# A change to a kernel

A Trainium2 kernel in raw Bass. Each change is traced through the code before it is run; then its result is given, and at the end why.

## The inputs

From the reference program:

~~~python
D_MODEL = 1024
BATCH = 1
SEQ = 512
DEPTH = 1
D_MIX = D_MODEL
D_ATTN = D_MIX // 2
D_LRU = D_MIX - D_ATTN
HEAD_DIM = 64
N_ATTN_HEADS = D_ATTN // HEAD_DIM
N_LRU_BLOCKS = 8
LRU_BLOCK = D_LRU // N_LRU_BLOCKS
CONV_WIDTH = 4
LRU_C = 8.0
Q_BLOCK = 128
N_GROUPS = 4
EXPERTS_PER_GROUP = 4
N_EXPERTS = N_GROUPS * EXPERTS_PER_GROUP
TOP_K_IN_GROUP = 2
D_EXPERT = D_MODEL // 2
LN_EPS = 1e-5
RMS_EPS = 1e-6
NEG_INF = -1e30
DEEPNORM_ALPHA = (2.0 * DEPTH) ** 0.25
DEEPNORM_BETA = (8.0 * DEPTH) ** -0.25
D_IN = 3 * D_ATTN + N_ATTN_HEADS + 2 * D_LRU
_first_inputs = first_inputs
_narrow_inputs = first_inputs
GRID_W = 64
CTX_LEN = 256
NA_HEADS = 8
NA_WIN_R = 8
NA_WIN_C = 16
GQA_HEADS = 8
GQA_KV_HEADS = 2
ROPE_THETA = 10000.0
N_EXPERTS_2 = 32
TOP_K = 4
D_FF = D_MODEL
SWIGLU_LIMIT = 7.0
SWIGLU_ALPHA = 1.702
EXPERT_BLOCK = 128
NORM_EPS = 1e-6
NA_WIDTH = NA_HEADS * HEAD_DIM
GQA_WIDTH = GQA_HEADS * HEAD_DIM
GQA_KV_WIDTH = GQA_KV_HEADS * HEAD_DIM
def setup_inputs(seed=0):
    out = dict(first_inputs(seed))
    for name, value in second_inputs(seed + 1).items():
        if name != "x":
            out[name + "_2"] = value
    return out
def setup_inputs(seed=0):
    import zlib
    import numpy as np
    out = dict(_drawn_inputs(seed))
    spreads = {}
    factors = {'ctx_2': 6.953,
     'c_ctx_2': 2.818,
     'b_mod_2': 8.0,
     'g_pre_mix_2': 8.0,
     'g_post_mix_2': 8.0,
     'g_pre_ffn_2': 8.0,
     'g_post_ffn_2': 28.038,
     'rpb_2': 51.382,
     'g_qnorm_2': 8.0,
     'g_knorm_2': 8.0,
     'b_router_2': 47.466,
     'b_gu_2': 43.319,
     'b_dn_2': 64.0}
    for name, (base, spread) in spreads.items():
        noise = np.random.default_rng([zlib.crc32(name.encode()), seed]).standard_normal(out[name].shape)
        drawn = base * np.exp(spread * noise) if base else spread * noise
        out[name] = __import__('jax').numpy.asarray(drawn.astype(out[name].dtype))
    for name, factor in factors.items():
        out[name] = (out[name] * factor).astype(out[name].dtype)
    return out
~~~

## The kernel

This version passes the check below. Parts that the changes do not touch are left out, as marked.

~~~python
from collections import namedtuple
from contextlib import ExitStack, contextmanager
import concourse.bass as bass
from concourse import mybir
F32 = mybir.dt.float32
F32R = mybir.dt.float32r
I32 = mybir.dt.int32
U32 = mybir.dt.uint32
ALU = mybir.AluOpType
ACT = mybir.ActivationFunctionType
AX = mybir.AxisListType
P = 128
D = 1024
KD = D // P
T = 512
TT = T // P
CTX = 256
# ... lines 18 to 22 left out
NEG = -1e30
SLOTS = 6
HI_SLOTS = 3
AHEAD = 2
CHUNK = 2048
# ... lines 28 to 39 left out
    def link(ins):
        count[0] += 1
        ins.then_inc(sem, 1)
        eng.wait_ge(sem, count[0])
# ... lines 44 to 46 left out
    before = nc.snapshot_sems()
# ... lines 48 to 55 left out
def pieces(slots, split):
    size = CHUNK // split
    return [t[:, i * size:(i + 1) * size] for t in slots for i in range(split)]
def stream_sems(nc, ctx, prefix, k, used=None, after=None, offset=0, more_hi=(), slots=SLOTS, split=1):
    s = Parts()
    s.hi_made = nc.alloc_semaphore(name=f"{prefix}_hi_made")
    s.lo_made = nc.alloc_semaphore(name=f"{prefix}_lo_made")
    s.chunk_used = used if used is not None else nc.alloc_semaphore(name=(f"{prefix}_chunk_used"))
    s.after, s.offset, s.ahead, s.ahead_landed = after, offset, 0, ()
    s.raw = pieces([k.ring[:, i, :] for i in range(slots)], split)
    s.lo = pieces([k.ring_lo[:, i, :] for i in range(slots)], split)
    s.hi = pieces([k.hi_ring[:, i, :] for i in range(HI_SLOTS)] + list(more_hi), split)
# ... lines 68 to 71 left out
def load_chunk(sp, k, s, src, c, per=0, j=0):
# ... lines 73 to 97 left out
def make_hi(act, k, s, c, per=0, j=0, whole=False):
    landed(act, s, c, per, j)
    if whole:
        act.wait_ge(s.hi_made, per * j + c)
        act.sem_inc(s.hi_made, 1)
        return
    if per or c >= len(s.hi):
        act.wait_ge(s.chunk_used, used_by(s, c - len(s.hi), per, j))
    act.activation(s.hi[c % len(s.hi)], s.raw[c % len(s.raw)], ACT.Copy).then_inc(s.hi_made, 1)
def make_lo(dve, k, s, c, per=0, j=0, whole=False):
    dve.wait_ge(s.hi_made, per * j + c + 1)
    if whole:
        dve.wait_ge(s.lo_made, per * j + c)
        dve.sem_inc(s.lo_made, 1)
        return
    dve.tensor_tensor(s.lo[c % len(s.lo)], s.raw[c % len(s.raw)], s.hi[c % len(s.hi)].bitcast(F32),
                      ALU.subtract).then_inc(s.lo_made, 1)
def chunk_halves(pe, k, s, c, width, per=0, j=0):
    pe.wait_ge(s.lo_made, per * j + c + 1)
    hi = s.hi[c % len(s.hi)].rearrange("p (a b) -> p a b", b=width)
    lo = s.lo[c % len(s.lo)].rearrange("p (a b) -> p a b", b=width)
    return hi, lo
NBIAS = 6 * KD
# ... lines 121 to 150 left out
        total = KD * len(jobs)
        first = total - 2 * (len(slots) - early)
# ... lines 153 to 226 left out
    after = [sum(o[0] <= n for o in outs) for n in range(len(chunks))]
# ... lines 228 to 231 left out
    total, part = ([at[:, c + KD * i:c + KD * i + KD] for i in range(2)] for c in (96, 112))
# ... lines 233 to 235 left out
    turned, bias_turned = k.psum[:, 0, 0:nrows], k.psum[:, 1, 0:2 * NBIAS]
# ... lines 237 to 245 left out
        ss = stream_sems(nc, ctx, "in1s", k, used=s.multiplied, after=after)
# ... lines 247 to 326 left out
            def turn_x(i):
                for t in range(TT):
                    ins = pe.transpose(k.psum[:, TURN[i], t * P:(t + 1) * P], xn[:, t, i * P:(i + 1) * P], k.ident[:])
                ins.then_inc(s.turned, 1)
# ... lines 331 to 570 left out
def column_chunk(w, first, width=256):
# ... lines 572 to 601 left out
        e, y, y2, log, turned = (small[:, 32 * i:32 * i + 32] for i in range(5))
# ... lines 603 to 810 left out
def attend(nc, k, name, spec, probs, turned, make, first=(), ahead=()):
# ... lines 812 to 814 left out
    hi, lo = turned
# ... lines 816 to 837 left out
    logits = k.psum[:, 0:4, :].rearrange("p (b a) n -> p b (a n)", b=2)
    with stage(nc) as ctx:
        s = sems(nc, ctx, name, "scored", "biased", "max_ready", "exp_done", "inverted", "scaled", "turned", "rounded",
                 "split", "mixed", "out_hi", "out_lo")
        hooks = make(nc, ctx)
        neg_max, total, inverse = k.small[:, 0:2], k.small[:, 8:12], k.small[:, 16:20]
# ... lines 844 to 950 left out
        def _(dve):
# ... lines 952 to 954 left out
            def find_max(u):
                h, t = u // TILES, u % TILES
                dve.wait_ge(s.scored, u + 1)
                if spec.bias is not None:
                    part, bias = spec.bias(logits[:, u % 2, :], h, t)
# ... lines 960 to 999 left out
def forgetting_attention(nc, k, a, q, kf, v, o, fixed, mod_rows, bias_rows, following, raw):
# ... lines 1001 to 1005 left out
    probs, turned = probabilities(k)
    spec = Parts()
    spec.n = lambda t: (t + 1) * P
    spec.splits, spec.bias, spec.late = False, None, {}
    def products(h, t):
        n = (t + 1) * P
        cols, last = slice(0, n), slice(n - P, n)
# ... lines 1013 to 1024 left out
    def make(nc, ctx):
# ... lines 1026 to 1032 left out
        def sync(sp):
# ... lines 1034 to 1046 left out
            for b in range(4):
                row, half = (2, 2, 6, 6)[b], slice(512 * (b % 2), 512 * (b % 2) + 512)
# ... lines 1049 to 1132 left out
def block_one_mixer(nc, k, a):
# ... lines 1134 to 1142 left out
    arena = k.arena
# ... lines 1144 to 1147 left out
    def area(first, n, cols, dtype=F32):
        t = (k.arena if dtype is F32 else k.arena_r)[:, first:first + n * cols]
        return t.rearrange("p (a b) -> p a b", a=n)
    xn = area(0, TT, D)
# ... lines 1152 to 1165 left out
    for first, kind, put in ((gate0, "F", lambda h: put_f(xb, 2 * h, 3)), (gate0 + DA, "F", lambda h: put_f(gb, 2 * h)),
                             (0, "F", lambda h: put_f(q, 2 * h, scale=HD ** -0.5)), (DA, "F", lambda h: put_f(kf, 2 * h)),
                             (2 * DA, "T", lambda h: put_t(v, 256 * h))):
# ... lines 1169 to 1180 left out
    fixed.ident, fixed.causal = tail[:, 1792:1792 + P], tail[:, 1920:1920 + P]
# ... lines 1182 to 1186 left out
    raw, lower = ([t[:, c:c + CHUNK] for c in (4096, 6144, 10240, 0)] for t in (k.arena, k.arena_r))
# ... lines 1188 to 1190 left out
    mixed = [[x[:, j, :] for x in (b1, b2) for j in range(4)] for b1, b2 in ((o_hi, lru_hi), (o_lo, lru_lo))]
# ... lines 1192 to 1204 left out
def wide(ap, axis, n):
    ap = ap.unsqueeze(axis)
    shape = list(ap.shape)
    shape[axis] = n
    return ap.broadcast_to(shape)
def router_weights(k, width):
    return k.rows[:, 1, 0:KD * width].rearrange("p (k n) -> p k n", k=KD)
def router_bias(k, width):
    return k.rows[:, 1, KD * width:KD * width + width]
def row_chunk(w, c):
    return w[256 * c:256 * c + 256, :].rearrange("(k p) n -> p k n", p=P)
def project_and_normalise(nc, k, name, first, mixed, weights, tmp, upper, lower, last, rows, routers, xn, u):
    W = sum(ws.shape[1] for ws, _ in routers)
    router, bias = router_weights(k, W), router_bias(k, W)
    at = k.small
    inv1, root1, inv2, root2 = (at[:, 64 + 4 * i:68 + 4 * i] for i in range(4))
    squares1, squares2 = at[:, 80:84], at[:, 84:88]
# ... lines 1222 to 1232 stand in the diff
        def _(sp):
            if first:
                sp.dma_start(k.pair[0:4 * KD, 0, 0:P], first.columns[1]).then_inc(s.columns, 16)
            if last is not None:
                sp.dma_start(raw[3].rearrange("p (a b) -> p a b", a=last.shape[1]), last).then_inc(s.last, 16)
# ... lines 1238 to 1240 left out
            for ws, bs in routers:
# ... lines 1242 to 1244 left out
                sp.dma_start(bias[:, c:c + n], bs.partition_broadcast(P)).then_inc(s.router, 16)
# ... lines 1246 to 1253 stand in the diff
            def multiply_branches(t):
                if t >= 1:
                    pe.wait_ge(s.part, t)
                for kk in range(KD):
                    c, j, b = kk // 2, kk % 2, kk // 4
                    if t == 0:
                        if j == 0:
                            pe.wait_ge(s.w_lo, c + 1)
                        pe.wait_ge(s.m_lo, kk + 1)
# ... lines 1263 to 1273 left out
            def sum_squares():
                pe.wait_ge(s.columns, 16)
                pe.transpose(k.psum[:, 7, 0:4 * KD], k.pair[0:4 * KD, 0, 0:P], k.ident[0:4 * KD, 0:4 * KD])
                pe.wait_ge(s.b_summed, 4)
# ... lines 1278 to 1413 left out
        def _(dve):
# ... lines 1415 to 1481 left out
            if first:
# ... lines 1483 to 1490 left out
                for b, sq in enumerate(first.squares):
                    dve.wait_ge(s.b_squared, b + 1)
                    dve.tensor_tensor(sq[:, 0:2, :], sq[:, 0:2, :], sq[:, 2:4, :], ALU.add).then_inc(s.b_summed, 1)
                    dve.wait_ge(s.b_summed, 2 * b + 1)
                    dve.tensor_tensor(sq[:, 0, :], sq[:, 0, :], sq[:, 1, :], ALU.add).then_inc(s.b_summed, 1)
                dve.wait_ge(s.summed, 1)
                link(dve.tensor_scalar(branch_inv, k.psum[:, 6, 0:2 * TT], 1.0 / DA, 1e-6, ALU.mult, ALU.add))
                dve.reciprocal(branch_inv, branch_inv).then_inc(s.b_inverted, 1)
                dve.wait_ge(s.b_rooted, 1)
            for c in range(lower, 4):
                if c >= upper:
                    dve.wait_ge(s.w_hi, c - upper + 1)
                dve.tensor_tensor(lo[c], raw[c], hi[c].bitcast(F32), ALU.subtract).then_inc(s.w_lo, 1)
# ... lines 1504 to 1515 left out
def route(nc, k, name, experts, top, groups, m):
    E, G = experts, groups
    W = E + G
    Q = TT * top
    R = k.route
    NI = R.max_items + 1
    R.ahead_landed = [nc.alloc_semaphore(name=f"{name}_ahead{i}") for i in range(chunks_ahead(m))]
    R.y_ready = nc.alloc_semaphore(name=f"{name}_y_ready")
# ... lines 1524 to 1535 stand in the diff
            n = 1
            for x in shape:
                n *= x
            ap = (k.arena_r if rounded else k.arena)[:, ROUTE_AT + at[0]:ROUTE_AT + at[0] + n]
            at[0] += n
            if len(shape) == 1:
                return ap
# ... lines 1543 to 1549 stand in the diff
        total, shifted = take(TT), take(TT, top)
        count_i, padded_i, padded, upto, start, passed = (take(E) for _ in range(6))
        expert, first_slot, far = take(1), take(1), take(1)
        pos, spread = take(TT * E), take(top, TT * E)
        posf, pos_i, slot_i, item_i, slot_f, item_f, place, token = (take(Q) for _ in range(8))
        at[0] += at[0] % 2
# ... lines 1556 to 1570 stand in the diff
            if con is not None:
                sp.dma_start(con.rows, con.src).then_inc(s.con_landed, 16)
            if biased:
                b_up = m.bias[0]
                for t in range(TT):
                    sp.dma_start(b_down[32 * t:32 * t + m.experts], m.bias[1]).then_inc(s.bias_landed, 16)
                sp.wait_ge(s.logits, 1)
                for half in range(2):
                    sp.dma_start(k.rows[32 * half:32 * half + m.experts].rearrange("p a d -> p (a d)"), b_up
# ... lines 1580 to 1587 stand in the diff
                    sp.wait_ge(s.y_made, t + 1)
                    sp.dma_start(m.y[t * P:(t + 1) * P, :], first_y[t]).then_inc(R.y_ready, 16)
        @block.gpsimd
        def _(pool):
            pool.tensor_scalar(first_slot, k.token[:, 0:1], float(P), None, ALU.mult)
            pool.tensor_scalar(far, k.token[:, 0:1], float(BEYOND), None, ALU.add)
            for r in range(top):
                ins = pool.tensor_scalar(token[:, r * TT:(r + 1) * TT], k.token[:],
                                         float((0 if biased else r * T) - BEYOND), None, ALU.add)
            ins.then_inc(s.ready, 1)
            pool.memset(xg, 0.0)
            if biased:
                pool.memset(bias_hl.bitcast(F32), 0.0)
                for sel in sel_up:
                    ins = pool.memset(sel.bitcast(F32), 0.0)
                ins.then_inc(s.bias_zero, 1)
                pool.wait_ge(s.weighed, 1)
                for r in range(top):
                    pool.tensor_tensor(shares[r], chosen[:, r], wide(R.weight[:, :, r], 2, E), ALU.mult).then_inc(s.comb, 1)
                for r in range(1, top):
                    pool.wait_ge(s.comb, top + r - 1)
                    pool.tensor_tensor(k.comb[:] if r == top - 1 else shares[0], shares[0], shares[r],
                                       ALU.add).then_inc(s.comb, 1)
                weight = R.weight[:, :, 0:top].rearrange("p t r -> p r t")
                by_rank = lambda part: part.rearrange("p (r t) -> p r t", r=top)
                pool.tensor_copy(by_rank(w_part[:, 0]), weight).then_inc(s.parted, 1)
                pool.wait_ge(s.parted, 1)
                pool.tensor_tensor(by_rank(w_part[:, 1]), weight, by_rank(w_part[:, 0]).bitcast(F32),
                                   ALU.subtract).then_inc(s.parted, 1)
            pool.wait_ge(s.placed, 1)
# ... lines 1618 to 1626 stand in the diff
            pe.wait_ge(s.chosen, 1)
            pe.matmul(k.psum[:, RANKS, 0:(TT + 1) * E], before, picked.rearrange("p t e -> p (t e)"), start=True, stop=False)
            for t in range(TT):
                ins = pe.matmul(k.psum[:, RANKS, (t + 1) * E:(TT + 1) * E], ones, wide(picked[:, t, :], 1, TT - t),
# ... lines 1631 to 1633 left out
            pe.matmul(k.psum[:, ROW, 0:NI], expert.broadcast_to([P, P]), k.ident[:, 0:NI], start=True,
                      stop=True).then_inc(s.expert_row, 1)
            def first_rows(t):
                for hf in range(2):
                    rows = slice(32 * t, 32 * t + m.experts)
                    ins = pe.matmul(k.psum[:, 2 * (t % 2) + hf, :], comb_t[rows], b_down[rows, 512 * hf:512 * hf + 512],
                                    start=True, stop=True)
                ins.then_inc(s.summed, 1)
            if biased:
                pe.wait_ge(s.comb, 2 * top - 1)
# ... lines 1644 to 1653 stand in the diff
                    q = r * TT + t
                    if t == TT - 1:
                        pe.wait_ge(s.slot_hot, r + 1)
# ... lines 1657 to 1662 stand in the diff
                first_rows(3)
                pe.wait_ge(s.weighted, 1)
                for q in range(Q):
                    ins = pe.matmul(k.psum[:, TURNED, 0:2 * NI], slot_hot[:, q, :], weighted[:, q, :], start=q == 0, stop=q == Q - 1)
                ins.then_inc(s.shared, 1)
            if con is not None:
                for t in range(TC):
                    pe.wait_ge(s.con_scaled, t + 1)
                    for kk in range(KD):
# ... lines 1672 to 1677 stand in the diff
            act.activation(ones, k.ones[:], ACT.Copy).then_inc(s.halves, 1)
# ... lines 1679 to 1695 stand in the diff
                act.activation(bias_hl[0:64, :], bias_raw, ACT.Copy).then_inc(s.bias_hi, 1)
                act.wait_ge(s.comb_turned, 1)
# ... lines 1698 to 1703 stand in the diff
                    act.activation(first_y[t], k.psum[:, first:first + 2, :].rearrange("p b n -> p (b n)"),
                                   ACT.Copy).then_inc(s.y_made, 1)
            if con is not None:
                act.wait_ge(s.con_ready, 1)
                act.activation(con.rstd, con.inv, ACT.Sqrt).then_inc(s.con_root, 1)
                act.wait_ge(s.con_root, 1)
                for t in range(TC):
                    act.activation(con.rows[:, t, :], con.rows[:, t, :], ACT.Copy,
                                   scale=con.rstd[:, t:t + 1]).then_inc(s.con_scaled, 1)
                act.wait_ge(s.con_turned, 1)
# ... lines 1714 to 1747 stand in the diff
            link(ins)
# ... lines 1749 to 1755 left out
            some = [chosen[:, r].rearrange("p t e -> p (t e)") for r in range(top)]
            if top == 4:
                link(dve.tensor_tensor(pairs, chosen[:, 0:2].rearrange("p r t e -> p r (t e)"),
                                       chosen[:, 2:4].rearrange("p r t e -> p r (t e)"), ALU.add))
# ... lines 1760 to 1775 stand in the diff
            link(dve.tensor_scalar(padded_i.bitcast(I32), count_i.bitcast(I32), 2 * SKIP - P, None, ALU.bitwise_and))
            link(dve.tensor_copy(padded, padded_i.bitcast(I32)))
            link(dve.tensor_tensor_scan(upto, k.ones[:, 0:E], padded, 0.0, ALU.mult, ALU.add))
            dve.tensor_tensor(start, upto, padded, ALU.subtract)
            link(dve.tensor_scalar(passed[:, 0:E - 1], upto[:, 0:E - 1], first_slot, None, ALU.is_le))
            dve.tensor_reduce(expert, passed[:, 0:E - 1], AX.X, ALU.add).then_inc(s.expert, 1)
            rank = k.psum[:, RANKS, 0:TT * E].rearrange("p (t e) -> p t e", t=TT)
# ... lines 1783 to 1788 stand in the diff
            dve.tensor_copy(slot_f, slot_i.bitcast(I32)).then_inc(s.placed, 1)
            link(dve.tensor_copy(item_f, item_i.bitcast(I32)))
            dve.tensor_tensor(place, token, slot_f, ALU.subtract)
            link(dve.tensor_tensor(item_hot, wide(k.iota[:, 0:NI], 1, Q), wide(item_f, 2, NI), ALU.is_equal))
            dve.tensor_tensor(placed, item_hot, wide(place, 2, NI), ALU.mult)
            for r in range(top):
                q = slice(r * TT, r * TT + TT - 1)
                dve.tensor_tensor(slot_hot[:, q, :], wide(k.iota[:], 1, TT - 1), wide(slot_f[:, q], 2, P),
                                  ALU.is_equal).then_inc(s.slots, 1)
            dve.tensor_scalar(R.last[:], upto[:, E - 1:E], 1.0 / P, -1.0, ALU.mult, ALU.add)
            if con is not None:
                dve.wait_ge(s.con_squared, TC)
                link(dve.tensor_scalar(con.inv, con.squares, 1.0 / D, 1e-6, ALU.mult, ALU.add))
# ... lines 1802 to 1826 stand in the diff
    return k.arena_r[:, at:at + 2 * D], [k.arena_r[:, at + 2 * D + P * i:at + 2 * D + P * i + P] for i in range(2)], first_y
def chunks_ahead(m):
    return min(SLOTS * m.split, 2 * KD * m.width * m.split // CHUNK)
def up_chunks(m, e, part):
    w, first = part
# ... lines 1832 to 1837 left out
def experts(nc, k, name, m, ending):
    R = k.route
# ... lines 1840 to 1848 left out
    biased = m.bias is not None
    at = [0]
    def take(n, rounded=False, rows=P):
        at[0] += n
        return (k.arena_r if rounded else k.arena)[0:rows, at[0] - n:at[0]]
    def tiles(n, rounded=False):
        return take(n * P, rounded).rearrange("p (k n) -> p k n", k=n)
    xg = take(D)
    xw = [tiles(KD) for _ in range(2)] if WHOLE else None
    x_hi, x_lo = [tiles(KD, True) for _ in range(2)], [tiles(KD, True) for _ in range(2)]
# ... lines 1859 to 1875 left out
    with stage(nc) as ctx:
# ... lines 1877 to 1879 left out
        ss = stream_sems(nc, ctx, name, k, offset=FIRST, more_hi=more_hi, split=SPLIT)
        ss.ahead, ss.ahead_landed = chunks_ahead(m), R.ahead_landed
# ... lines 1882 to 1948 left out
        def _(pe):
            n = pe.value_load(R.last[0:1, 0:1], min_val=0, max_val=R.max_items - 1) + 1
            def turn_x(j, first=False):
                pe.wait_ge(R.gathered, 16 * j + 16)
                if not first:
                    pe.wait_ge(s.h_lo, j - 1)
                    pe.wait_ge(s.x_lo, j)
                for kk in range(KD):
                    ins = pe.transpose(k.psum[:, TB + kk // 4, (kk % 4) * P:(kk % 4 + 1) * P],
                                       xg[:, kk * P:(kk + 1) * P], k.ident[:])
                ins.then_inc(s.x_turned, 1)
# ... lines 1960 to 1966 left out
            def up(p, half, c0, per, j, before=None):
                for i in range(KD // KPC):
# ... lines 1969 to 1977 left out
                    for kk in range(KPC):
                        kd = KPC * i + kk
                        for b in range(BANKS):
                            out = k.psum[:, UP + BANKS * half + b, :]
                            cols = slice(512 * b, 512 * b + 512)
                            if c in WHOLE:
                                raw = ss.raw[c % SLOTS].rearrange("p (a b) -> p a b", b=m.width)[:, kk, cols]
# ... lines 1985 to 1989 left out
            def down(j, c0, per, jj):
                pe.wait_ge(s.h_lo, jj)
                for q in range(nB):
# ... lines 1993 to 1995 left out
                    for kk in range(KPD):
                        kf = KPD * q + kk
                        for hf in range(2):
                            ins = split3(pe, k.psum[:, YB + hf, :], (h_hi[:, kf, :], h_lo[:, kf, :]),
# ... lines 2000 to 2006 stand in the diff
            for kk in range(KD):
                ins = pe.transpose(k.psum[:, TB + kk // 4, (kk % 4) * P:(kk % 4 + 1) * P],
                                   xg[:, kk * P:(kk + 1) * P], k.ident[:])
            ins.then_inc(s.x_turned, 1)
            up(0, 1, nA, 0, 0)
            with pe.Fori(0, PAIRS) as i:
                for p in (1, 2):
                    j = 2 * i + p
                    with pe.If(j < n):
                        pe.wait_ge(s.x_lo, j + 1)
# ... lines 2017 to 2028 left out
        def _(act):
            n = act.value_load(R.last[0:1, 0:1], min_val=0, max_val=R.max_items - 1) + 1
            def read_x(j, p, free=True):
                act.wait_ge(s.x_turned, j + 1)
                if free:
                    act.wait_ge(s.x_lo, j)
                part, banks = turned_banks(x_hi[p], KD)
                act.activation(part, banks, ACT.Copy).then_inc(s.x_hi, 1)
                if WHOLE:
                    part, banks = turned_banks(xw[p], KD)
                    act.activation(part, banks, ACT.Copy).then_inc(s.x_whole, 1)
# ... lines 2040 to 2052 left out
                act.activation(part, banks, ACT.Copy).then_inc(s.h_hi, 1)
            def put_y(j):
# ... lines 2055 to 2063 stand in the diff
                if c == nA - 1:
                    read_x(1, 1)
# ... lines 2066 to 2093 left out
        def _(dve):
# ... lines 2095 to 2098 left out
            def lo_x(j, p):
                dve.wait_ge(s.x_hi, j + 1)
                if WHOLE:
                    dve.wait_ge(s.x_whole, j + 1)
                part, banks = turned_banks(x_lo[p], KD)
                dve.tensor_tensor(part, banks, turned_banks(x_hi[p], KD)[0].bitcast(F32), ALU.subtract).then_inc(s.x_lo, 1)
            def lo_h(j):
                dve.wait_ge(s.h_hi, j + 1)
                part, banks = turned_banks(h_lo, FK)
                dve.tensor_tensor(part, banks, turned_banks(h_hi, FK)[0].bitcast(F32), ALU.subtract).then_inc(s.h_lo, 1)
# ... lines 2109 to 2124 left out
            def silu_up(j, used):
# ... lines 2126 to 2128 left out
                dve.wait_ge(s.part_read, 2 * j + 2)
                dve.sem_inc(s.h_part, 1)
# ... lines 2131 to 2138 stand in the diff
                if c == nA - 1:
                    lo_x(1, 1)
# ... lines 2141 to 2183 left out
def combine_and_normalise(nc, k, a, y, gate_dram, xn, ahead, con, finished, chunk_used, offset):
    R = k.route
    got = k.arena[:, 4096:4096 + 2 * TT * D].rearrange("p (m d) -> p m d", d=D)
    gate, gain, bias = k.rows[:, 0, :], k.rows[:, 1, :], k.pair.rearrange("p a n -> p (a n)")
# ... lines 2188 to 2233 left out
    def scalar(act):
        def weigh(t):
            act.wait_ge(landed_y[2 * t], 16)
            act.activation(got[:, 2 * t, :], got[:, 2 * t, :], ACT.Copy, scale=R.weight[:, t, 0:1]).then_inc(s.weighted, 1)
# ... lines 2238 to 2285 left out
        link = chain(dve, s.chain)
# ... lines 2287 to 2328 left out
def combine_and_store(nc, k, y, gain_dram, gate_dram, out, finished, *rest):
    R = k.route
    total = k.arena[:, 4096:4096 + TT * D].rearrange("p (t d) -> p t d", t=TT)
# ... lines 2332 to 2365 left out
        link = chain(dve, s.chain)
# ... lines 2367 to 2390 left out
def context_tiles(k, a):
# ... lines 2392 to 2394 left out
    c.turned = k.arena[:, 19456:19456 + KD * CTX].rearrange("p (k n) -> p k n", k=KD)
# ... lines 2396 to 2399 left out
    KEYS = T + CTX
# ... lines 2401 to 2413 left out
def block_one_moe(nc, k, a):
    k.route.max_items = 23
# ... lines 2416 to 2419 left out
    xn = k.arena[:, 0:TT * D].rearrange("p (t d) -> p t d", t=TT)
# ... lines 2421 to 2491 left out
def second_in(nc, k, a, xn, u, chunks, qb, kb, tables, ahead):
# ... lines 2493 to 2498 left out
    after = [sum(o[0] <= n for o in outs) for n in range(len(chunks))]
    stores = [m for m, (_, use, _) in enumerate(outs) if "store" in use]
    scratch = k.ring[:, 4:6, :].rearrange("p a n -> p (a n)")
    squares, pieces = scratch[:, 0:2048], scratch[:, 2048:3072]
# ... lines 2503 to 2510 left out
    with stage(nc) as ctx:
        s = sems(nc, ctx, "in2", "multiplied", "emptied", "turned", "whole", "u_hi", "u_lo", "rot_loaded", "q_mean", "q_root",
                 "k_mean", "k_root", "rotated", "bias_loaded", "chain", "chain_act")
        stored = [nc.alloc_semaphore(name=f"in2_stored{i}") for i in range(4)]
        ss = stream_sems(nc, ctx, "in2", k, used=s.multiplied, after=after, slots=4)
        ss.ahead = ahead
# ... lines 2517 to 2534 left out
        def _(pe):
            def turn_x(i):
                if i >= 2:
                    pe.wait_ge(s.whole, i - 1)
                for t in range(TT):
                    ins = pe.transpose(k.psum[:, 4 + i % 2, t * P:(t + 1) * P], xn[:, t, i * P:(i + 1) * P], k.ident[:])
                ins.then_inc(s.turned, 1)
# ... lines 2542 to 2673 left out
SLOTS_OF = 6
def probabilities(k):
    turned = k.hi_ring.rearrange("p a n -> p (a n)").rearrange("p (s b g n) -> p s b g n", s=2, b=2, g=SLOTS_OF)
    return [k.rows[:, 0, :], k.rows[:, 1, :], k.pair.rearrange("p a n -> p (a n)")], (turned[:, 0], turned[:, 1])
def neighbour_attention(nc, k, a, qa, ka, va, oat):
    KEYS = T + CTX
# ... lines 2680 to 2685 left out
    probs, turned = probabilities(k)
# ... lines 2687 to 2694 left out
        pieces = [(0, T, KEYS), (CTX, near[t][0] * P, near[t][0] * P + 2 * P)]
# ... lines 2696 to 2705 left out
        first, step = [(0, 3), (1, 1), (2, 1), (4, 1)][t]
# ... lines 2707 to 2718 left out
    spec.products, spec.bias, spec.mix, spec.out = products, bias, mix, out
# ... lines 2720 to 2794 left out
def grouped_attention(nc, k, a, qr, kr, kvb, obt):
    KEYS = T + CTX
# ... lines 2797 to 2801 left out
    probs, turned = probabilities(k)
# ... lines 2803 to 2805 left out
    spec.bias = None
# ... lines 2807 to 2833 left out
    first = [*keys(0), asked(0)]
# ... lines 2835 to 2855 left out
    hi = [k.hi_ring[:, i, :] for i in range(HI_SLOTS)] + [fourth]
    raw, lo = [k.ring[:, i, :] for i in range(4)], [k.ring_lo[:, i, :] for i in range(4)]
# ... lines 2858 to 2944 left out
def block_two_mixer(nc, k, a):
    def area(first, n, cols, dtype=F32):
        t = (k.arena if dtype is F32 else k.arena_r)[:, first:first + n * cols]
        return t.rearrange("p (a b) -> p a b", a=n)
    xn = area(0, TT, D)
    u = (area(4096, KD, T, F32R), area(8192, KD, T, F32R))
    KEYS = T + CTX
    ka, va, kvb = area(16384, 4, KEYS), area(19456, TT + TC, DA), area(22528, TT + TC, 2 * KV)
    qa, qb = area(0, 4, T), area(2048, TT, DA)
    def use_f(dst, j0, first, uu, tokens, scale=1.0):
# ... lines 2955 to 2984 left out
    second_in(nc, k, a, xn, u, [dict(src=column_chunk(w, c), uses=uses) for c, uses in chunks],
              q_heads, kb, tables, len(IN2_FIRST))
# ... lines 2987 to 3002 left out
    mixed = [[x[:, kk, :] for kk in range(KD)] for x in zt]
# ... lines 3004 to 3007 left out
    k.route.max_items = 47
# ... lines 3009 to 3023 left out
        k.ring, k.ring_lo = sb_twice("ring", [P, SLOTS, CHUNK])
        k.hi_plain, k.hi_ring = sb_twice("hi_ring", [P, HI_SLOTS, CHUNK])
        k.x = sb("x", [P, TT, D])
        k.ident, k.ones, k.before, k.causal = (sb(n, [P, P]) for n in ("ident", "ones", "before", "causal"))
# ... lines 3028 to 3040 left out
        k.arena, k.arena_r = sb_twice("arena", [P, ARENA])
        k.psum = ctx.enter_context(nc.psum_tensor("psum_all", [P, 8, 512], F32))
        k.route = Parts()
        k.route.expert_i, k.route.expert_f = sb("expert_i", [P, 48], I32), sb("expert_f", [P, 48])
        k.route.ids, k.route.dest = sb("ids", [P, 48], I32), sb("dest", [P, 48], I32)
        k.route.last, k.route.weight = sb("last", [P, 1], I32), sb("weight", [P, TT, 4])
        k.route.share, k.comb = sb("share", [P, 48]), sb("comb", [P, TT, 32])
# ... lines 3048 to 3052 left out
        k.xn_dram = nc.dram_tensor("xn_dram", (T, D), F32).ap()
# ... lines 3054 to 3081 left out
~~~

## The check

Each version is built for the chip and then run in the instruction-level simulator with its race detector on. The run must end, and the outputs must be finite and agree with the reference within bounds. A version can fail by a data race, a semaphore race, a deadlock, NaN or inf, wrong values, a read of memory that it has not written, or a refusal by the build. The simulator fills memory that was never written with NaN and refuses most reads of bytes that still belong to an earlier tile. The race detector takes semaphore waits and drains, with what follows from them, as order. Queue order serves between TensorE's matmuls and transposes, except in the row-tile case below; on another engine it does not order a compute instruction's write after an earlier compute instruction's read, whatever the distance. It also counts as data races, when nothing orders them, two engines on one PSUM bank and 32-partition quadrant, reads included; two matmuls from different row tiles of one tiling mode into one bank and quadrant; and two Pool instructions in which different Q7 cores both read or both write the same 16 partitions, the cores being counted from each operand's start partition. A wait on an engine's compute instruction covers its earlier compute instructions. Most reads of SBUF or PSUM bytes last written under another tensor's name are refused, padding included.

## Change 1, to the kernel above

~~~diff
--- before.py
+++ after.py
@@ -1222,11 +1222,12 @@
     sums1, sums2, minus1, minus2 = (at[:, 104 + 4 * i:108 + 4 * i] for i in range(4))
     branch_inv, branch_root = at[:, 88:96], at[:, 96:104]
     hi, lo, raw = weights
+    k.route.x_stored = nc.alloc_semaphore(name=f"{name}_x_stored")
     two = lambda t: x_rows(k.psum[:, 2 * (t % 2):2 * (t % 2) + 2, :])
     x_rows = lambda ap: ap.rearrange("p a n -> p (a n)")
     with stage(nc) as ctx:
         s = sems(nc, ctx, name, "rows", "router", "last", "w_hi", "w_lo", "multiplied", "emptied", "chain", "squared1", "inverted1",
-                 "rooted1", "mixed", "squared2", "inverted2", "rooted2", "done", "turned", "put", "scored", "stored", "m_hi", "m_lo", "b_squared", "b_summed",
+                 "rooted1", "mixed", "squared2", "inverted2", "rooted2", "done", "turned", "put", "scored", "m_hi", "m_lo", "b_squared", "b_summed",
                  "meant1", "meant2", "columns", "summed", "b_inverted", "b_rooted", "half", "part")
         block = ctx.enter_context(nc.Block())
         @block.sync
@@ -1246,8 +1247,7 @@
                 c += n
             for t in range(TT):
                 sp.wait_ge(s.done, t + 1)
-                sp.dma_start(k.xn_dram[t * P:(t + 1) * P, :], xn[:, t, :]).then_inc(s.stored, 16)
-            sp.wait_ge(s.stored, 16 * TT)
+                sp.dma_start(k.xn_dram[t * P:(t + 1) * P, :], xn[:, t, :]).then_inc(k.route.x_stored, 16)
             sp.wait_ge(s.router, 32 * len(routers))
         @block.tensor
         def _(pe):
@@ -1524,12 +1524,13 @@
     R.gathered = nc.alloc_semaphore(name=f"{name}_gathered")
     biased = m.bias is not None
     RANKS, TURNED, LIST, ROW = (4, 5, 6, 7) if biased else (1, None, 3, 2)
+    X_BANKS = slice(6, 8) if biased else slice(2, 4)
     BEYOND = T if biased else top * T
     with stage(nc) as ctx:
         s = sems(nc, ctx, name, "chain", "ready", "halves", "gexp_in", "gexp", "wexp_in", "wexp", "chosen", "ranked",
                  "expert", "expert_row", "slots", "listed", "items", "logits", "weighed", "comb", "comb_turned", "comb_read",
                  "summed", "y_made", "parted", "weighted", "shared", "placed", "slot_hot", "ids", "bias_landed", "bias_zero",
-                 "bias_hi", "con_landed", "con_squared", "con_ready", "con_root", "con_scaled", "con_turned")
+                 "bias_hi", "list_read", "sent", "w_hi", "x_turned", "x_hi", "con_landed", "con_squared", "con_ready", "con_root", "con_scaled", "con_turned")
         con = m.context
         at = [0]
         def take(*shape, rounded=False):
@@ -1543,7 +1544,7 @@
             letters = "abcd"[:len(shape)]
             return ap.rearrange(f"p ({' '.join(letters)}) -> p {' '.join(letters)}",
                                 **{x: y for x, y in zip(letters, shape)})
-        bias, logits = router_bias(k, W), take(TT, W)
+        bias, logits = router_bias(k, W), take(TT, E)
         before, ones = take(P, rounded=True), take(P, rounded=True)
         scores, best, index, index_f = take(TT, E), take(TT, 8), take(TT, 8).bitcast(U32), take(Q)
         chosen, pairs, picked = take(top, TT, E), take(2, TT * E), take(TT + 1, E, rounded=True)
@@ -1556,15 +1557,18 @@
         item_hot, placed, slot_hot = take(Q, NI), take(Q, NI, rounded=True), take(Q, P, rounded=True)
         if G:
             below, first = take(P), take(TT)
-            g_cand, g_hot, g_best, g_shift, g_total = (
-                take(TT, G), take(TT, G), take(TT), take(TT, G), take(TT))
+            g_log, g_cand, g_other, g_best, g_shift, g_total = (
+                take(TT, G), take(TT, G), take(TT, G), take(TT), take(TT, G), take(TT))
         if biased:
             shares = [take(TT, E) for _ in range(top)]
             w_part, weighted, comb_t = take(2, Q, rounded=True), take(Q, 2 * NI, rounded=True), take(P)
             bias_hl, sel_up, first_y = expert_bias(k)
             bias_raw, b_down = k.rows[0:64].rearrange("p a d -> p (a d)"), k.pair.rearrange("p a d -> p (a d)")
         assert at[0] <= FIRST_Y_AT - ROUTE_AT
-        xg = k.arena[:, 0:D]
+        xg, x_hi, x_lo = k.arena[:, 0:D], k.arena_r[:, D:2 * D], k.arena_r[:, 3 * D:4 * D]
+        raw = pieces([k.ring[:, i, :] for i in range(SLOTS)], m.split)
+        hi, lo = pieces([k.hi_ring[:, 0, :]], m.split)[0], pieces([k.ring_lo[:, 0, :]], m.split)[0]
+        x_banks = k.psum[:, X_BANKS, :].rearrange("p b n -> p (b n)")
         block = ctx.enter_context(nc.Block())
         @block.sync
         def _(sp):
@@ -1580,8 +1584,10 @@
                                  ).then_inc(s.bias_landed, 16)
             sp.wait_ge(s.items, 1)
             e = sp.value_load(R.expert_i[0:1, 0:1], min_val=0, max_val=E - 1)
-            raw = pieces([k.ring[:, i, :] for i in range(SLOTS)], m.split)
+            sp.wait_ge(R.x_stored, 16 * TT)
             for c, src in enumerate(first_chunks(m, e)):
+                if c == chunks_ahead(m) // 2:
+                    sp.wait_ge(s.sent, 1)
                 sp.dma_start(raw[c].rearrange("p (a b) -> p a b", a=src.shape[1]), src).then_inc(R.ahead_landed[c], 16)
             if biased:
                 for t in range(TT):
@@ -1618,9 +1624,11 @@
             for r in range(top):
                 q = r * TT + TT - 1
                 pool.tensor_scalar(slot_hot[:, q, :], k.iota[:], slot_f[:, q:q + 1], None, ALU.is_equal).then_inc(s.slot_hot, 1)
+            pool.wait_ge(R.x_stored, 16 * TT)
             pool.wait_ge(s.ids, 1)
             pool.indirect_dma_start(xg, None, m.x, bass.IndirectOffsetOnAxis(ap=R.ids[:, 0:1].bitcast(U32), axis=0),
                                     bounds_check=T - 1, oob_is_err=False).then_inc(R.gathered, 16)
+            pool.sem_inc(s.sent, 1)
         @block.tensor
         def _(pe):
             pe.wait_ge(s.halves, 2)
@@ -1644,10 +1652,6 @@
                 for t in range(TT):
                     ins = pe.transpose(k.psum[0:m.experts, TURNED, t * P:(t + 1) * P], k.comb[:, t, :], k.ident[:])
                 ins.then_inc(s.comb_turned, 1)
-                pe.wait_ge(s.bias_landed, 96)
-                pe.wait_ge(s.comb_read, TT)
-                first_rows(0)
-                first_rows(1)
             for r in range(top):
                 pe.wait_ge(s.slots, r + 1)
                 for t in range(TT):
@@ -1657,6 +1661,10 @@
                     ins = pe.matmul(k.psum[:, LIST, 0:NI], slot_hot[:, q, :], placed[:, q, :], start=q == 0, stop=q == Q - 1)
             ins.then_inc(s.listed, 1)
             if biased:
+                pe.wait_ge(s.bias_landed, 96)
+                pe.wait_ge(s.comb_read, TT)
+                first_rows(0)
+                first_rows(1)
                 pe.wait_ge(s.y_made, 1)
                 first_rows(2)
                 pe.wait_ge(s.y_made, 2)
@@ -1672,6 +1680,11 @@
                         ins = pe.transpose(k.psum[:, CONTEXT_BANKS[kk // 2], kk % 2 * CTX + t * P:kk % 2 * CTX + (t + 1) * P],
                                            con.rows[:, t, kk * P:(kk + 1) * P], k.ident[:])
                 ins.then_inc(s.con_turned, 1)
+            pe.wait_ge(s.list_read, 1)
+            pe.wait_ge(R.gathered, 16)
+            for kk in range(KD):
+                ins = pe.transpose(x_banks[:, kk * P:(kk + 1) * P], xg[:, kk * P:(kk + 1) * P], k.ident[:])
+            ins.then_inc(s.x_turned, 1)
         @block.scalar
         def _(act):
             act.activation(before, k.before[:], ACT.Copy).then_inc(s.halves, 1)
@@ -1679,17 +1692,17 @@
             if G:
                 act.wait_ge(s.gexp_in, 1)
                 act.activation(g_shift, g_shift, ACT.Exp).then_inc(s.gexp, 1)
+            act.wait_ge(s.wexp_in, 1)
+            act.activation(shifted, shifted, ACT.Exp).then_inc(s.wexp, 1)
             if con is not None:
                 act.wait_ge(s.con_landed, 16)
                 for t in range(TC):
                     act.activation(con.junk[:, t, :], con.rows[:, t, :], ACT.Square,
                                    accum_out=con.squares[:, t:t + 1]).then_inc(s.con_squared, 1)
-            act.wait_ge(s.wexp_in, 1)
-            act.activation(shifted, shifted, ACT.Exp).then_inc(s.wexp, 1)
-            act.wait_ge(s.expert_row, 1)
-            row = k.psum[:, ROW, 0:NI]
-            act.activation(R.expert_i[:, 0:NI], row, ACT.Copy).then_inc(s.items, 1)
             if biased:
+                act.wait_ge(s.expert_row, 1)
+                row = k.psum[:, ROW, 0:NI]
+                act.activation(R.expert_i[:, 0:NI], row, ACT.Copy).then_inc(s.items, 1)
                 act.activation(R.expert_f[:, 0:NI], row, ACT.Copy).then_inc(s.items, 1)
                 act.wait_ge(s.bias_landed, 96)
                 act.wait_ge(s.bias_zero, 1)
@@ -1698,6 +1711,8 @@
                 for t in range(TT):
                     act.activation(comb_t[32 * t:32 * t + m.experts], k.psum[0:m.experts, TURNED, t * P:(t + 1) * P],
                                    ACT.Copy).then_inc(s.comb_read, 1)
+                act.wait_ge(R.ahead_landed[0], 16)
+                act.activation(hi, raw[0], ACT.Copy).then_inc(s.w_hi, 1)
                 for t in range(TT):
                     act.wait_ge(s.summed, t + 1)
                     first = 2 * (t % 2)
@@ -1714,34 +1729,33 @@
                 for kk in range(KD):
                     act.activation(con.turned[:, kk, :], k.psum[:, CONTEXT_BANKS[kk // 2], kk % 2 * CTX:kk % 2 * CTX + CTX],
                                    ACT.Identity, bias=k.mod["shc"][:, kk:kk + 1], scale=k.mod["scc"][:, kk:kk + 1])
+                act.wait_ge(R.ahead_landed[0], 16)
+                act.activation(hi, raw[0], ACT.Copy).then_inc(s.w_hi, 1)
+            act.wait_ge(s.x_turned, 1)
+            act.activation(x_hi, x_banks, ACT.Copy).then_inc(s.x_hi, 1)
         @block.vector
         def _(dve):
             link = chain(dve, s.chain)
             psum = k.psum[:, 7, 0:TT * W].rearrange("p (t w) -> p t w", t=TT)
-            link(dve.tensor_tensor(logits, psum, wide(bias, 1, TT), ALU.add))
-            dve.sem_inc(s.logits, 1)
+            if G:
+                link(dve.tensor_tensor(g_log, psum[:, :, 0:G], wide(bias[:, 0:G], 1, TT), ALU.add))
+            dve.tensor_tensor(logits, psum[:, :, G:W], wide(bias[:, G:W], 1, TT), ALU.add).then_inc(s.logits, 1)
             dve.memset(picked[:, TT, :].bitcast(F32), 0.0)
+            dve.wait_ge(s.logits, 1)
             by_value = logits
             if G:
                 dve.tensor_scalar(below, k.iota[:], -128.0, None, ALU.add)
-                glog = logits[:, :, 0:G]
-                link(dve.tensor_reduce(g_best, glog, AX.X, ALU.max))
+                link(dve.tensor_reduce(g_best, g_log, AX.X, ALU.max))
                 for t in range(TT):
-                    ins = dve.scalar_tensor_tensor(out=g_cand[:, t, :], in0=glog[:, t, :], scalar=g_best[:, t:t + 1],
+                    ins = dve.scalar_tensor_tensor(out=g_cand[:, t, :], in0=g_log[:, t, :], scalar=g_best[:, t:t + 1],
                                                    in1=below[:, 0:G], op0=ALU.is_equal, op1=ALU.mult)
                 link(ins)
                 link(dve.tensor_reduce(first, g_cand, AX.X, ALU.min))
-                link(dve.tensor_tensor(g_hot, wide(below[:, 0:G], 1, TT), wide(first, 2, G), ALU.is_equal))
-                dve.tensor_tensor(g_shift, glog, wide(g_best, 2, G), ALU.subtract).then_inc(s.gexp_in, 1)
-                sel = wide(g_hot, 3, E // G)
-                four = lambda x: x.rearrange("p t (g e) -> p t g e", g=G)
-                for t in range(TT):
-                    ins = dve.tensor_tensor(four(scores)[:, t], four(logits[:, :, G:])[:, t], sel[:, t], ALU.mult)
-                link(ins)
-                link(dve.tensor_scalar(g_hot, g_hot, -1.0, -NEG, ALU.add, ALU.mult))
-                for t in range(TT):
-                    ins = dve.tensor_tensor(four(scores)[:, t], four(scores)[:, t], sel[:, t], ALU.add)
-                link(ins)
+                link(dve.tensor_tensor(g_other, wide(below[:, 0:G], 1, TT), wide(first, 2, G), ALU.not_equal))
+                dve.tensor_tensor(g_shift, g_log, wide(g_best, 2, G), ALU.subtract).then_inc(s.gexp_in, 1)
+                by_group = lambda x: x.rearrange("p t (g e) -> p (t g) e", g=G)
+                link(dve.scalar_tensor_tensor(out=by_group(scores), in0=wide(g_other.rearrange("p t g -> p (t g)"), 2, E // G),
+                                              scalar=NEG, in1=by_group(logits), op0=ALU.mult, op1=ALU.add))
                 by_value = scores
             for t in range(TT):
                 ins = dve.max(best[:, t, :], by_value[:, t, :])
@@ -1760,16 +1774,19 @@
                 some = [pairs[:, 0], pairs[:, 1]]
             dve.tensor_tensor(picked[:, 0:TT, :].rearrange("p t e -> p (t e)"), some[0], some[1], ALU.add).then_inc(s.chosen, 1)
             dve.tensor_tensor(shifted, best[:, :, 0:top], wide(best[:, :, 0], 2, top), ALU.subtract).then_inc(s.wexp_in, 1)
-            if G:
-                dve.wait_ge(s.gexp, 1)
-                link(dve.tensor_reduce(g_total, g_shift, AX.X, ALU.add))
-            dve.wait_ge(s.wexp, 1)
-            link(dve.tensor_reduce(total, shifted, AX.X, ALU.add))
-            if G:
-                link(dve.tensor_tensor(total, total, g_total, ALU.mult))
-            link(dve.reciprocal(total, total))
-            link(dve.tensor_tensor(R.weight[:, :, 0:top], shifted, wide(total, 2, top), ALU.mult))
-            dve.sem_inc(s.weighed, 1)
+            def weigh():
+                if G:
+                    dve.wait_ge(s.gexp, 1)
+                    link(dve.tensor_reduce(g_total, g_shift, AX.X, ALU.add))
+                dve.wait_ge(s.wexp, 1)
+                link(dve.tensor_reduce(total, shifted, AX.X, ALU.add))
+                if G:
+                    link(dve.tensor_tensor(total, total, g_total, ALU.mult))
+                link(dve.reciprocal(total, total))
+                link(dve.tensor_tensor(R.weight[:, :, 0:top], shifted, wide(total, 2, top), ALU.mult))
+                dve.sem_inc(s.weighed, 1)
+            if biased:
+                weigh()
             dve.wait_ge(s.ready, 1)
             dve.wait_ge(s.ranked, 1)
             link(dve.tensor_scalar(count_i.bitcast(I32), k.psum[:, RANKS, TT * E:(TT + 1) * E], P - 1.0, None, ALU.add))
@@ -1783,6 +1800,9 @@
             link(dve.tensor_tensor(pos.rearrange("p (t e) -> p t e", t=TT), rank, wide(start, 1, TT), ALU.add))
             link(dve.tensor_tensor(spread, chosen.rearrange("p r t e -> p r (t e)"), wide(pos, 1, top), ALU.mult))
             link(dve.tensor_reduce(posf, spread.rearrange("p r (t e) -> p (r t) e", t=TT), AX.X, ALU.add))
+            if not biased:
+                dve.wait_ge(s.expert_row, 1)
+                dve.tensor_copy(R.expert_i[:, 0:NI], k.psum[:, ROW, 0:NI]).then_inc(s.items, 1)
             link(dve.tensor_copy(pos_i.bitcast(I32), posf))
             dve.tensor_scalar(slot_i.bitcast(I32), pos_i.bitcast(I32), P - 1, None, ALU.bitwise_and)
             link(dve.tensor_scalar(item_i.bitcast(I32), pos_i.bitcast(I32), 7, None, ALU.logical_shift_right))
@@ -1802,25 +1822,36 @@
                 dve.reciprocal(con.inv, con.inv).then_inc(s.con_ready, 1)
             dve.wait_ge(s.listed, 1)
             listed = k.psum[:, LIST, 0:NI]
+            def split_first():
+                dve.wait_ge(s.w_hi, 1)
+                dve.tensor_tensor(lo, raw[0], hi.bitcast(F32), ALU.subtract)
+            def split_rows():
+                dve.wait_ge(s.x_hi, 1)
+                dve.tensor_tensor(x_lo, x_banks, x_hi.bitcast(F32), ALU.subtract)
             if biased:
                 dve.tensor_scalar(R.ids[:, 0:NI], listed, far, None, ALU.add).then_inc(s.ids, 1)
+                dve.tensor_scalar(R.dest[:, 0:NI], listed, far, None, ALU.add).then_inc(s.list_read, 1)
                 dve.wait_ge(s.parted, 2)
                 for part in range(2):
                     ins = dve.tensor_tensor(weighted[:, :, part * NI:(part + 1) * NI], item_hot,
                                             wide(w_part[:, part].bitcast(F32), 2, NI), ALU.mult)
                 ins.then_inc(s.weighted, 1)
-                dve.tensor_scalar(R.dest[:, 0:NI], listed, far, None, ALU.add)
                 dve.wait_ge(s.bias_hi, 1)
                 dve.tensor_tensor(bias_hl[32:64, :], bias_raw[32:64, :], bias_hl[32:64, :].bitcast(F32), ALU.subtract)
                 dve.wait_ge(s.bias_zero, 1)
                 dve.wait_ge(s.items, 2)
                 for j, sel in enumerate(sel_up):
                     dve.tensor_scalar(sel[0:64, :], wide(k.half_row[:, 0], 1, P), R.expert_f[0:64, j:j + 1], None, ALU.is_equal)
+                split_first()
                 dve.wait_ge(s.shared, 1)
                 dve.tensor_reduce(R.share[:, 0:NI], k.psum[:, TURNED, 0:2 * NI].rearrange("p (h i) -> p i h", h=2), AX.X, ALU.add)
             else:
                 link(dve.tensor_scalar(R.dest[:, 0:NI], listed, far, None, ALU.add))
                 dve.tensor_scalar(R.ids[:, 0:NI], R.dest[:, 0:NI], 2 * T + T - 1, None, ALU.bitwise_and).then_inc(s.ids, 1)
+                dve.sem_inc(s.list_read, 1)
+                weigh()
+                split_first()
+            split_rows()
 def expert_bias(k):
     at = FIRST_Y_AT + 3 * D
     first_y = [k.arena[:, 5 * D:6 * D]] + [k.arena[:, FIRST_Y_AT + D * i:FIRST_Y_AT + D * i + D] for i in range(3)]
@@ -2000,7 +2031,6 @@
                                          [x[:, kk, hf * 512:(hf + 1) * 512] for x in w],
                                          kf == 0, kf == FK - 1)
                     ins.then_inc(ss.chunk_used, 1)
-            turn_x(0, True)
             pe.wait_ge(s.x_lo, 1)
             up(0, 0, 0, 0, 0)
             pe.wait_ge(R.gathered, 32)
@@ -2055,9 +2085,7 @@
                 act.wait_ge(s.y_stored, 16 * j + 16)
                 act.activation(ysb.rearrange("p h n -> p (h n)"), k.psum[:, YB:YB + 2, :].rearrange("p b n -> p (b n)"),
                                ACT.Copy, scale=R.share[:, bass.ds(j, 1)] if biased else 1.0).then_inc(s.y_put, 1)
-            make_hi(act, k, ss, 0)
             make_hi(act, k, ss, 1)
-            read_x(0, 0, False)
             for c in range(nA + nC):
                 if c >= 2:
                     make_hi(act, k, ss, c, whole=c in WHOLE)
@@ -2131,8 +2159,11 @@
             dve.sem_inc(ss.chunk_used, FIRST)
             if biased:
                 dve.sem_inc(s.sel_up, 2)
-            make_lo(dve, k, ss, 0)
-            lo_x(0, 0)
+            dve.sem_inc(ss.hi_made, 1)
+            dve.sem_inc(ss.lo_made, 1)
+            dve.sem_inc(s.x_turned, 1)
+            dve.sem_inc(s.x_hi, 1)
+            dve.sem_inc(s.x_lo, 1)
             for c in range(nA + nC):
                 if c >= 1:
                     make_lo(dve, k, ss, c, whole=c in WHOLE)
~~~

### Trace

1. Hunks, in order.
- `project_and_normalise`: `s.stored` becomes `k.route.x_stored`, allocated before the stage. The final `sp.wait_ge(s.stored, 16 * TT)` goes.
- `route`: `X_BANKS` (6-7 biased, 2-3 otherwise), new semaphores, `logits` of TT×E, `g_log`/`g_other`, and views `x_hi`, `x_lo`, `raw`, `hi`, `lo`, `x_banks`.
- SP: waits `x_stored`, then `sent` before half of the chunks. Pool: waits `x_stored`, increments `sent`.
- PE: `first_rows(0)`, `(1)` move after `listed`; eight transposes of `xg` are added.
- ACT: `wexp` is earlier; `items` is biased only; `hi` and `x_hi` are added.
- DVE: logits split by group, a fused mask, `weigh()` late when unbiased, `expert_i` copied there, `split_first`, `split_rows`.
- `experts`: first transpose and splits removed; DVE adds five increments.

2. `x_stored` across stages. It is allocated ahead of `with stage(nc)`, so `before = nc.snapshot_sems()` sees it as existing, like `R.y_ready` in `route`. Four stores give 64. `xn_dram` is read by the gather: `pool.wait_ge(R.x_stored, 16 * TT)` stands before `indirect_dma_start(xg, None, m.x, ...)`, which closes DRAM.

3. The SBUF side of those stores: can route overwrite `xn` before the DMA reads it? `pool.memset(xg, 0.0)` writes arena 0:1024 before Pool's `x_stored` wait. If this `xn` started at arena 0, tile 0's store would race. The two `xn` definitions printed at arena 0 serve other calls: `second_in`, and block one's MoE, whose `combine_and_normalise` takes an `xn`. The arguments of both `project_and_normalise` calls are left out. SP's added wait does protect the ring, before `sp.dma_start(raw[c]...)`. The location stays undecided, and this remains the main risk.

4. DVE, unbiased start. `g_log` takes columns 0:G and is linked. `logits` takes G:W and increments `logits`; `dve.wait_ge(s.logits, 1)` precedes its use. `bias` in `k.rows` is overwritten by SP only after `s.logits` in the biased case, and the increment now sits on the reading instruction itself.

5. Mask. `g_other` is 0 for the chosen group and 1 otherwise. The score is `g_other*NEG + logits`: the logit inside the chosen group, about -1e30 outside. The top two of four lie inside. `by_group` merges t (step 16) with g (step 4, count 4), which is one uniform step of 4; `logits` is now contiguous, so this is legal. `g_other` is linked before use. The space of `logits` plus `g_log` equals the old TT×W.

6. `expert_i`, unbiased. DVE waits `expert_row`, and PE produces that from `expert`, incremented earlier by DVE: no cycle. The copy reads bank 2 and writes integers held exactly. `items` is 1 and SP loads. Biased keeps ACT, giving `items` 2, which DVE awaits.

7. Waits, biased. PE: comb, slots, `listed`, then `bias_landed` 96 (two halves and four tiles, 6×16), `comb_read` 4, `first_rows`. ACT: `items`, `bias_hi`, `comb_read`, then `ahead_landed[0]`. SP loads chunk 0 after `items` and `x_stored`; from the half on it needs `sent`, from Pool after `ids`, from DVE after `listed`. `listed` now precedes every `first_rows`, so it does not depend on `y_made`. ACT then meets `summed` 1 to 4, while PE's tiles 2 and 3 wait on `y_made` 1 and 2. DVE's `split_first` waits `w_hi`, which ACT reaches before `summed`. No cycle.

8. Waits, unbiased. `w_hi` is under `if con is not None`, so this branch needs a context. The kernel has `context_tiles` and a context path in route; which `m` carries it is left out. With it: `con_ready` is made by DVE before `listed`, `con_turned` by PE after `listed`, then `w_hi`. DVE raises `list_read` before `weigh()` and `split_first()`. PE goes on to gather and transpose. Closed, given the context.

9. PSUM banks of `x_banks`. Unbiased, banks 2-3: ROW's read precedes later links, and LIST's read is in `link(... R.dest ...)` before `dve.sem_inc(s.list_read, 1)`. Biased, banks 6-7: LIST is read twice, the second raising `list_read`; ROW is read by ACT before `y_made` 1, which PE awaited. DVE meanwhile reads TURNED, bank 5. ACT reads `x_banks` after `x_turned`, DVE after `x_hi`. The value of `CONTEXT_BANKS` is left out; bank 3 would already have clashed with the LIST read.

10. Placement. `experts` takes `xg` 0:D, then, with no `xw`, `x_hi[0]` D:2D, `x_hi[1]` 2D:3D, `x_lo[0]` 3D:4D. Route writes D:2D and 3D:4D through `arena_r`, the same name. `first_y[0]` at 5D fits that layout. Were `WHOLE` non-empty, `x_whole` would lack one increment and offsets would shift; the chosen offsets imply it is empty. `ring_lo` is the second name of `ring`, so `lo` replaces `raw[0]` in place, as in `make_lo`, and `hi` is `ss.hi[0]`.

11. `xg`: memset, then gather. Pool's wait on `ids` comes after `listed`, which needed `slot_hot` from Pool instructions later than the memset, so the memset is complete. PE waits `gathered` 16; all rows are written.

12. Semaphores in `experts`. DVE raises `hi_made` by 1 while ACT's `make_hi(1)` may raise it concurrently. Can DVE's wait for 2 be met wrongly? DVE's own increment precedes it in program order, so the second must be ACT's first: chunk 1. `lo_made` is DVE's alone. `x_turned`, `x_hi` and `x_lo` rise before PE passes `x_lo >= 1`, and PE then makes tile 1; ACT follows on `x_turned >= 2`. Counts match the old ones.

13. Weighing. Deadlock, masking, banks and counts close on printed lines, given the context and apart from the left-out value of `CONTEXT_BANKS`. The riskiest new access is the unawaited store of `xn` beside route's early writes, `pool.memset(xg, 0.0)` first; DRAM is closed by Pool's `x_stored` wait and the ring by SP's, while the arena location is not printed. No printed line shows an overlap, so a pass is forecast, with a data race as the chief alternative.

Verdict before the run: it passes the check (chance of passing: 64 in 100).

### Result

The version failed with a data race.

~~~text
RaceCondition: Single-core race (core 0)
WRITE(sb_arena) without proper synchronization with prior op READ(sb_arena) that updates out2_x_stored to 16, but this WRITE only waited on out2_x_stored >= 0 since its last clear or decrement (214 increments before that are not counted). The prior op is SDMA packets on HWDGE queue of SP (qSPDynamicHW) engines 0,1,2,3,4,5,6,7,8,9,10,11,12,13,14,15 (#324 on engine 0).
Prior Instruction I-10617 :  SP DMACopy wait:S[out2_done]>=1 out=[dt.float32@xn_dram_set:[[1024, 128], [1, 1024]]] in=[dt.float32@sb_arena_set:[[24832, 128], [1, 1024]]] queue=qSPDynamicHW mode=Copy oob_is_err=True cce_op=AluOpType.bypass single_packet=False ant_dge_precooked=True  update:S[out2_x_stored]+=16
Current Instruction I-11143 :  PL Memset out=[dt.float32@sb_arena_set:[[24832, 128], [1, 1024]]] mode=Const constant=0 
~~~

## Trying a fix

Step 3 found this hazard and left it undecided. In the message, the store that raises `out2_x_stored` to 16 is tile 0's read of `sb_arena`; `pool.memset(xg, 0.0)` is the unordered write. Pool must wait for all 64 before that memset, which also covers the gather.

~~~diff
--- before.py
+++ after.py
@@ -1602,4 +1602,5 @@
                                          float((0 if biased else r * T) - BEYOND), None, ALU.add)
             ins.then_inc(s.ready, 1)
+            pool.wait_ge(R.x_stored, 16 * TT)
             pool.memset(xg, 0.0)
             if biased:
@@ -1625,5 +1626,4 @@
                 q = r * TT + TT - 1
                 pool.tensor_scalar(slot_hot[:, q, :], k.iota[:], slot_f[:, q:q + 1], None, ALU.is_equal).then_inc(s.slot_hot, 1)
-            pool.wait_ge(R.x_stored, 16 * TT)
             pool.wait_ge(s.ids, 1)
             pool.indirect_dma_start(xg, None, m.x, bass.IndirectOffsetOnAxis(ap=R.ids[:, 0:1].bitcast(U32), axis=0),
~~~

The wait for 64 orders all four stores' reads before the memset and, on the same engine, before the gather. It depends only on stores already issued, so it closes no cycle, and `ready` is raised before it. Counts and space stay the same. The `x_hi` and `x_lo` writes follow the gather. What remains is a fault later in the biased branch or in left-out placements, so a pass is likely. Chance of passing: 83 in 100.

The patched version passed the check.

The run confirms that Pool's earlier wait ends the reported race; the patched version was not run on a chip. It cures the fault: the memset follows the store's read. It gives up an overlap: in the biased case the memsets of `bias_hl` and `sel_up` and the work on `shares` now wait as well. The forecast's "stores already issued" rests on left-out lines of `stage`; the pass shows no deadlock.

## Why change 1 failed

Before the change, `sp.wait_ge(s.stored, 16 * TT)` held SP's part of the stage until the stores had landed; how the end of `stage` holds Pool behind SP is left out. The deciding rule comes from the race check and from the Trainium skill's page on DMA: the full completion count is the ordering a kernel author has. On a chip nothing keeps the memset behind the DMA's read, so zeros could be stored into `xn_dram` and gathered later.

The trace in hindsight. Step 3 named the exact pair and kept it as the main risk, but set aside the evidence for the overlap: "The two `xn` definitions printed at arena 0 serve other calls". That was assumed. There are three such definitions; `block_one_mixer` also has `xn = area(0, TT, D)`. One definition may also serve two calls: in `block_two_mixer`, `xn = area(0, TT, D)` is the only `xn` printed, and `mixed`, the name of a parameter of `project_and_normalise`, is built later in that function, though the call itself is left out. With the old wait gone and the memset ahead of the new one, a race should have been taken as likely.

Step 3 also counts SP's wait as protecting the ring. The message places the source of the `out2` stores in the arena, and where the other call's `xn` lies is not printed, so that point stays open. Step 13 then counted an unproved overlap as grounds for a pass. Step 11 ordered the memset against the gather after it, not against the store before it. Why the message names `out2` and no earlier stage is not settled by the printed lines.

To carry over. When a wait for DMA stores at the end of a stage is moved into the next stage, check that every engine's first write to the stores' SBUF source is ordered after the new wait, on that engine or through another; a wait placed only before the DRAM read does not protect the source from writes ahead of it.
